# Two-layer mLSTM and RG-LRU trunk with cross-attention and PEER experts

A Trainium2 kernel in Tile, and a series of changes to it. Each change is traced through the code, then its result is given.

The kernel runs two layers over 256 tokens: a mixer (mLSTM, then RG-LRU) with cross-attention, followed by an expert layer that scores 128 by 128 experts. Every weight block listed in `plan` is loaded by `sync` into one of four `raw` slots and split into a high and a low F32R part in three `hl` slots, and `mm3` sums three products of these parts in PSUM. In `peer_layer`, `routing` selects 128 expert slots per token in slices between the first 64 `u_step` calls; one-hot matmuls then build the gate of each expert in `wp`, and `lo` and `hi` hold gate times activation for all experts. A last loop of 128 steps multiplies these coefficients with the `v` blocks into four PSUM banks, and `norm` adds the residual. The framework derives all semaphores from the reads and writes of each tile, and pool slots bound how far the engines run ahead.

## The inputs

The reference program's inputs, by name, type and shape:

~~~text
x: float32 [1, 256, 1024]
mem: float32 [1, 256, 1024]
mlstm_w_in: float32 [1, 1024, 3336]
mlstm_b_gates: float32 [1, 8]
mlstm_norm_g: float32 [1, 768]
rglru_w_in: float32 [1, 1024, 1792]
rglru_conv_w: float32 [1, 4, 768]
rglru_conv_b: float32 [1, 768]
rglru_w_a: float32 [1, 8, 96, 96]
rglru_b_a: float32 [1, 768]
rglru_w_x: float32 [1, 8, 96, 96]
rglru_b_x: float32 [1, 768]
rglru_lam: float32 [1, 768]
xattn_w_kv: float32 [2, 1024, 512]
w_out: float32 [2, 1024, 1024]
ln1_g: float32 [2, 1024]
ln1_b: float32 [2, 1024]
peer_w_q: float32 [2, 1024, 2048]
peer_subkeys: float32 [2, 2, 128, 128]
peer_u: float32 [2, 16384, 1024]
peer_v: float32 [2, 16384, 1024]
ln2_g: float32 [2, 1024]
ln2_b: float32 [2, 1024]
~~~

## The kernel

This version passes the check below.

~~~python
import math
from contextlib import ExitStack
import concourse.bass as bass
import concourse.tile as tile
from concourse import mybir
F32 = mybir.dt.float32
F32R = mybir.dt.float32r
F16 = mybir.dt.float16
I32 = mybir.dt.int32
U32 = mybir.dt.uint32
AF = mybir.ActivationFunctionType
ALU = mybir.AluOpType
AX = mybir.AxisListType
PSUM = bass.MemoryType.PSUM
P = 128
D = 1024
T = 256
DT = 8
ALPHA = 4.0 ** 0.25
EPS = 1e-5
GSCALE = 32768.0
N0 = 64
NEG = -1.0e30
SENT = -3.0e38
RAW_BUFS, HL_BUFS = 4, 3
POOL_COLS = 768
ROUTE_US = 1.6
CAND = [(0, 1, 16, 0), (1, 1, 8, 16), (2, 1, 5, 24), (3, 1, 4, 29), (4, 1, 3, 33), (5, 3, 2, 36), (8, 8, 1, 42)]
NCAND = 50
LO, HI, ALL = slice(0, 64), slice(64, 128), slice(0, 128)
KMAP = [[(0, 0, ALL)], [(0, 1, LO), (1, 1, HI)], [(1, 0, ALL)], [(2, 0, ALL)], [(2, 1, LO), (3, 1, HI)], [(3, 0, ALL)]]
class Trunk:
    def __init__(self, ctx, tc, A, out):
        self.ctx, self.tc, self.nc, self.A, self.out = ctx, tc, tc.nc, A, out
        pool = lambda name, bufs=1, **k: ctx.enter_context(tc.tile_pool(name=name, bufs=bufs, **k))
        self.const = pool("const")
        self.raw = pool("raw", RAW_BUFS)
        self.hl = pool("hl", HL_BUFS)
        self.small = pool("small", 2)
        self.psA = pool("psA", 6, space=PSUM)
        self.psB = pool("psB", 2, space=PSUM)
        self.items = []
        self.n_load = self.n_split = self.n_got = 0
        self.loaded, self.split = {}, {}
    def bankA(self):
        return self.psA.tile([P, 512], F32, name="bankA")
    def bankB(self):
        return self.psB.tile([P, 512], F32, name="bankB")
    def add(self, ap, n, dest=None, pool_cols=None):
        self.items.append((ap, n, dest, pool_cols))
    def pump(self, upto):
        nc = self.nc
        upto = min(upto, len(self.items))
        while self.n_split < upto:
            self.load_to(self.n_split + RAW_BUFS)
            i = self.n_split
            ap, n, dest, pc = self.items[i]
            r = self.loaded.pop(i)
            if dest is None:
                h = self.hl.tile([P, D], F32R, name="wH")[:, :n]
                l = self.hl.tile([P, D], F32R, name="wL")[:, :n]
            else:
                h, l = dest()
            nc.scalar.copy(h, r)
            k = min(n, self.pool_cols if pc is None else pc)
            if k:
                nc.gpsimd.tensor_sub(l[:, :k], r[:, :k], h[:, :k].bitcast(F32))
            if k < n:
                nc.vector.tensor_sub(l[:, k:], r[:, k:], h[:, k:].bitcast(F32))
            self.split[i] = (h, l)
            self.n_split += 1
        self.load_to(self.n_split + RAW_BUFS)
    def load_to(self, upto):
        while self.n_load < min(upto, len(self.items)):
            ap, n = self.items[self.n_load][:2]
            r = self.raw.tile([P, D], F32, name="raw")[:, :n]
            self.nc.sync.dma_start(r, ap)
            self.loaded[self.n_load] = r
            self.n_load += 1
    def next(self):
        i = self.n_got
        self.pump(i + HL_BUFS)
        self.n_got += 1
        return self.split.pop(i)
    pool_cols = POOL_COLS
    def mm3(self, out, sH, sL, mH, mL, start, stop):
        mm = self.nc.tensor.matmul
        mm(out, sH, mH, start=start, stop=False, skip_group_check=True)
        mm(out, sH, mL, start=False, stop=False, skip_group_check=True)
        mm(out, sL, mH, start=False, stop=stop, skip_group_check=True)
    def proj_t(self, ntile, mov):
        mH, mL = mov
        banks = [self.bankA() for _ in range((ntile + 1) // 2)]
        for dt in range(DT):
            h, l = self.next()
            for j in range(ntile):
                c = slice(j * P, (j + 1) * P)
                self.mm3(banks[j // 2][:, (j % 2) * T:(j % 2 + 1) * T], h[:, c], l[:, c],
                         mH[:, dt, :], mL[:, dt, :], dt == 0 and j % 2 == 0, dt == DT - 1)
        return banks
    def proj_n(self, splits, stat, order=range(DT)):
        sH, sL = stat
        banks = [[self.bankA() for _ in splits] for _ in range(2)]
        for n, dt in enumerate(order):
            h, l = self.next()
            for tt in range(2):
                t = slice(tt * P, (tt + 1) * P)
                c = 0
                for b, w in enumerate(splits):
                    self.mm3(banks[tt][b][:, :w], sH[:, dt, t], sL[:, dt, t], h[:, c:c + w], l[:, c:c + w],
                             n == 0, n == DT - 1)
                    c += w
        return banks
    def split_to(self, dH, dL, src):
        self.nc.scalar.copy(dH, src)
        self.nc.vector.tensor_sub(dL, src, dH.bitcast(F32))
    def fp32(self, out, lhsT, rhs, start=True, stop=True):
        self.nc.tensor.matmul(out, lhsT, rhs, start=start, stop=stop, skip_group_check=True)
    def constants(self):
        nc, A, c = self.nc, self.A, self.const
        self.xH = c.tile([P, DT, T], F32R, name="xH")
        self.xL = c.tile([P, DT, T], F32R, name="xL")
        self.x = c.tile([P, 2, D], F32, name="x")
        tmp = self.tc.tile_pool(name="setup", bufs=1)
        w = tmp.__enter__()
        ji = w.tile([P, P], I32, name="ji")
        nc.gpsimd.iota(ji, pattern=[[1, P]], base=0, channel_multiplier=-1)
        self.ident = c.tile([P, P], F32, name="ident")
        nc.vector.tensor_scalar(self.ident, ji, 0.0, None, op0=ALU.is_equal)
        self.maskn = c.tile([P, P], F32, name="maskn")
        nc.vector.tensor_scalar(self.maskn, ji, 0.0, NEG, op0=ALU.is_lt, op1=ALU.mult)
        fi = w.tile([P, P], I32, name="fi")
        nc.gpsimd.iota(fi, pattern=[[1, P]], base=0, channel_multiplier=0)
        self.iota4 = c.tile([P, P, 4], F16, name="iota4")
        nc.vector.tensor_copy(self.iota4, fi.unsqueeze(2).to_broadcast([P, P, 4]))
        self.iotaf = c.tile([P, 64], F32, name="iotaf")
        nc.vector.tensor_copy(self.iotaf, fi[:, :64])
        self.eps = c.tile([P, 1], F32, name="eps")
        nc.vector.memset(self.eps, EPS)
        tmp.__exit__(None, None, None)
    def norm(self, y, g_ap, b_ap, last):
        nc, tc, A = self.nc, self.tc, self.A
        with ExitStack() as ctx:
            w = ctx.enter_context(tc.tile_pool(name="ln", bufs=1))
            g = w.tile([P, D], F32, name="g")
            b = w.tile([P, D], F32, name="b")
            bc = lambda ap: bass.AP(tensor=ap.tensor, offset=ap.offset, ap=[[0, P], [1, D]])
            nc.scalar.dma_start(g, bc(g_ap))
            nc.scalar.dma_start(b, bc(b_ap))
            st = w.tile([P, 2, 2, 6], F32, name="st")
            mv = w.tile([P, 2, 2], F32, name="mv")
            rs = w.tile([P, 2], F32, name="rs")
            x = self.x
            for tt in range(2):
                for k in range(2):
                    xs = x[:, tt, k * 512:(k + 1) * 512]
                    nc.vector.scalar_tensor_tensor(xs, xs, ALPHA, y[tt][k], op0=ALU.mult, op1=ALU.add)
                    nc.vector.bn_stats(st[:, tt, k, :], xs)
                nc.vector.bn_aggr(mv[:, tt, :], st[:, tt].rearrange("p a b -> p (a b)"))
                nc.scalar.activation(rs[:, tt:tt + 1], mv[:, tt, 1:2], AF.Sqrt, bias=self.eps)
                nc.vector.reciprocal(rs[:, tt:tt + 1], rs[:, tt:tt + 1])
                for k in range(2):
                    ks = slice(k * 512, (k + 1) * 512)
                    xs = x[:, tt, ks]
                    nc.vector.tensor_scalar(xs, xs, mv[:, tt, 0:1], rs[:, tt:tt + 1], op0=ALU.subtract, op1=ALU.mult)
                    nc.vector.tensor_mul(xs, xs, g[:, ks])
                    nc.vector.tensor_add(xs, xs, b[:, ks])
                    if last:
                        nc.sync.dma_start(self.out[tt * P:(tt + 1) * P, ks], xs)
                        continue
                    p = self.bankA()
                    for j in range(4):
                        dt = 4 * k + j
                        nc.tensor.transpose(p[:, j * P:(j + 1) * P], x[:, tt, dt * P:(dt + 1) * P], self.ident)
                    t = slice(tt * P, (tt + 1) * P)
                    self.split_to(self.xH[:, 4 * k:4 * k + 4, t], self.xL[:, 4 * k:4 * k + 4, t],
                                  p.rearrange("p (a t) -> p a t", a=4))
    def mem_kv(self, w, layer):
        nc = self.nc
        kb, vb = self.bankA(), self.bankA()
        mH, mL = self.mem
        for c in range(4):
            h, l = self.next()
            for e in range(2):
                dt = 2 * c + e
                o = e * 512
                for j in range(2):
                    cs = slice(o + j * P, o + (j + 1) * P)
                    self.mm3(kb[:, j * T:(j + 1) * T], h[:, cs], l[:, cs], mH[:, dt, :], mL[:, dt, :],
                             dt == 0 and j == 0, dt == DT - 1)
                vs = slice(o + 256, o + 512)
                for m in range(2):
                    ms = slice(m * P, (m + 1) * P)
                    self.mm3(vb[:, m * T:(m + 1) * T], mH[:, dt, ms], mL[:, dt, ms], h[:, vs], l[:, vs],
                             dt == 0 and m == 0, dt == DT - 1)
        self.kmT = w.tile([P, 2, 2, T], F32, name="kmT")
        self.vm = w.tile([P, 2, 4, P], F32, name="vm")
        nc.gpsimd.memset(self.kmT, 0.0)
        nc.gpsimd.memset(self.vm, 0.0)
        v4 = vb.rearrange("p (m h d) -> p m h d", m=2, h=4)
        for e in range(2):
            es = slice(e * 64, (e + 1) * 64)
            nc.scalar.copy(self.kmT[es, e], kb[es, :].rearrange("p (a b) -> p a b", a=2))
            nc.scalar.copy(self.vm[:, :, e::2, es], v4[:, :, e::2, :])
    def xattn_scores(self, w, xqT):
        nc = self.nc
        self.pr = []
        for tt in range(2):
            pr = w.tile([P, 4, T], F32, name=f"pr{tt}")
            mx = w.tile([P, 4], F32, name=f"mx{tt}")
            sm = w.tile([P, 4], F32, name=f"sm{tt}")
            for hp in range(2):
                s = self.bankA()
                for e in range(2):
                    self.fp32(s[:, e * T:(e + 1) * T], xqT[:, hp, tt * P:(tt + 1) * P], self.kmT[:, e, hp, :])
                hs = slice(2 * hp, 2 * hp + 2)
                nc.vector.tensor_reduce(mx[:, hs], s.rearrange("p (a b) -> p a b", a=2), axis=AX.X, op=ALU.max)
                nc.vector.tensor_scalar(mx[:, hs], mx[:, hs], -0.125, None, op0=ALU.mult)
                for e in range(2):
                    h = 2 * hp + e
                    nc.scalar.activation(pr[:, h, :], s[:, e * T:(e + 1) * T], AF.Exp, bias=mx[:, h:h + 1],
                                         scale=0.125, accum_out=sm[:, h:h + 1])
            nc.vector.reciprocal(sm, sm)
            for h in range(4):
                nc.vector.tensor_scalar(pr[:, h, :], pr[:, h, :], sm[:, h:h + 1], None, op0=ALU.mult)
            self.pr.append(pr)
    def xattn_out(self, w):
        nc = self.nc
        for hp in range(2):
            o = self.bankB()
            for e in range(2):
                h = 2 * hp + e
                p = self.bankA()
                for m in range(2):
                    for tt in range(2):
                        nc.tensor.transpose(p[:, m * T + tt * P:m * T + (tt + 1) * P],
                                            self.pr[tt][:, h, m * P:(m + 1) * P], self.ident)
                pT = w.tile([P, 2, T], F32, name="pT", bufs=2)
                nc.vector.tensor_copy(pT.rearrange("p a b -> p (a b)"), p)
                for m in range(2):
                    self.fp32(o[:, :T], self.vm[:, m, h, :], pT[:, m, :], e == 0 and m == 0, e == 1 and m == 1)
            self.split_to(self.mixH[:, 6 + hp, :], self.mixL[:, 6 + hp, :], o[:, :T])
    def mem_dest(self, w):
        self.mem = (w.tile([P, DT, T], F32R, name="memH"), w.tile([P, DT, T], F32R, name="memL"))
    def flat(self, t, k):
        return t[:, 4 * k:4 * k + 4, :].rearrange("p a b -> p (a b)")
    def mlstm_layer(self):
        nc, tc, A = self.nc, self.tc, self.A
        with ExitStack() as ctx:
            w = ctx.enter_context(tc.tile_pool(name="mix0", bufs=1))
            self.mem_dest(w)
            self.mixH = w.tile([P, DT, T], F32R, name="mixH")
            self.mixL = w.tile([P, DT, T], F32R, name="mixL")
            bg = w.tile([4, 2], F32, name="bg")
            nc.scalar.dma_start(bg, A["b_gates"])
            nc.scalar.dma_start(self.x, A["x"])
            ng = w.tile([P, 768], F32, name="ng")
            ap = A["norm_g"]
            nc.scalar.dma_start(ng, bass.AP(tensor=ap.tensor, offset=ap.offset, ap=[[0, P], [1, 768]]))
            X = (self.xH, self.xL)
            si = w.tile([4, 4, P], I32, name="si")
            nc.gpsimd.iota(si, pattern=[[1, 4], [0, P]], base=0, channel_multiplier=-1)
            sel = w.tile([4, 4, P], F32, name="sel")
            nc.vector.tensor_scalar(sel, si, 0.0, None, op0=ALU.is_equal)
            self.next(), self.next()
            kg = self.proj_t(7, X)
            kT = w.tile([P, 4, 2, T], F32, name="kT")
            nc.gpsimd.memset(kT[:, :, 1, :], 0.0)
            for tl in range(6):
                src = kg[tl // 2][:, (tl % 2) * T:(tl % 2 + 1) * T]
                for h, part, rows in KMAP[tl]:
                    nc.scalar.activation(kT[rows, h, part, :], src[rows], AF.Copy, scale=192.0 ** -0.5)
            g2 = w.tile([4, 2, T], F32, name="g2")
            nc.scalar.activation(g2[:, 0, :], kg[3][0:4, :T], AF.Identity, bias=bg[:, 0:1])
            nc.scalar.activation(g2[:, 1, :], kg[3][32:36, :T], AF.Identity, bias=bg[:, 1:2])
            qx = self.proj_t(8, X)
            qT = w.tile([P, 8, T], F32, name="qT")
            for b in range(4):
                nc.scalar.copy(qT[:, 2 * b:2 * b + 2, :].rearrange("p a b -> p (a b)"), qx[b])
            ig, fg = g2[:, 0, :], g2[:, 1, :]
            gt = w.tile([4, 8, T], F32, name="gt")
            ab, e, wv, ln, nc_, lf, F, a = (gt[:, i, :] for i in range(8))
            nc.vector.scalar_tensor_tensor(ab, fg, -1.0, fg, op0=ALU.mult, op1=ALU.min)
            nc.scalar.activation(e, ab, AF.Exp)
            nc.vector.tensor_scalar(wv, e, 1.0, None, op0=ALU.add)
            nc.scalar.activation(ln, wv, AF.Ln)
            nc.vector.scalar_tensor_tensor(nc_, wv, -1.0, e, op0=ALU.add, op1=ALU.subtract)
            nc.vector.scalar_tensor_tensor(lf, fg, 0.0, ln, op0=ALU.min, op1=ALU.subtract)
            nc.vector.tensor_add(lf, lf, nc_)
            nc.vector.memset(ab, 1.0)
            nc.vector.tensor_tensor_scan(F, ab, lf, 0.0, op0=ALU.mult, op1=ALU.add)
            rt = w.tile([64, T], F32, name="rt")
            nc.vector.memset(rt, 0.0)
            nc.vector.tensor_sub(rt[0:4, :], ig, F)
            M = w.tile([4, T], F32, name="M")
            nc.vector.tensor_tensor_scan(M, rt[0:4, :], rt[0:4, :], 0.0, op0=ALU.max, op1=ALU.max)
            nc.vector.tensor_add(a, F, M)
            nc.vector.tensor_copy(rt[32:36, :], a)
            nc.vector.tensor_scalar(M, M, -1.0, None, op0=ALU.mult)
            self.next(), self.next()
            self.mem_kv(w, 0)
            vb = self.proj_n((512, 256), X)
            v1 = w.tile([P, 2, 4, 193], F32, name="v1")
            nc.vector.memset(v1[:, :, :, 192:193], 1.0)
            for tt in range(2):
                for h in range(4):
                    c0, c1 = h * 192, (h + 1) * 192
                    for b0, b1, bk in ((0, 512, 0), (512, 768, 1)):
                        s0, s1 = max(c0, b0), min(c1, b1)
                        if s0 < s1:
                            nc.vector.tensor_copy(v1[:, tt, h, s0 - c0:s1 - c0], vb[tt][bk][:, s0 - b0:s1 - b0])
            tp = self.bankB()
            for tt in range(2):
                nc.tensor.transpose(tp[:, tt * 64:(tt + 1) * 64], rt[:, tt * P:(tt + 1) * P], self.ident[:64, :64])
            tpv = tp[:, :128].rearrange("p (a b) -> p a b", a=2)
            ac = w.tile([P, 2, 4], F32, name="ac")
            em = w.tile([P, 2, 4], F32, name="em")
            nc.vector.tensor_copy(ac, tpv[:, :, 0:4])
            nc.scalar.activation(em, tpv[:, :, 32:36], AF.Exp, scale=-1.0)
            self.xattn_scores(w, qT[:, 6:8, :])
            pw = w.tile([P, 4, 384], F32, name="pw")
            for h in range(4):
                parts = [(part, tl) for tl in range(6) for hh, part, _ in KMAP[tl] if hh == h]
                S, W = self.bankA(), self.bankB()
                for n, (part, tl) in enumerate(parts):
                    self.fp32(S[:, 0:T], kT[:, h, part, 0:P], qT[:, tl, :], n == 0, n == 1)
                for n, (part, tl) in enumerate(parts):
                    self.fp32(S[:, T:384], kT[:, h, part, P:T], qT[:, tl, P:T], False, n == 1)
                self.fp32(W[:, 0:T], sel[:, h, :], M, True, False)
                self.fp32(W[:, 0:P], self.ident, self.maskn, False, True)
                self.fp32(W[:, T:384], sel[:, h, :], M[:, P:T], False, False)
                self.fp32(W[:, T:384], self.ident, self.maskn, False, True)
                nc.scalar.activation(pw[:, h, 0:T], W[:, 0:T], AF.Exp, bias=ac[:, 0, h:h + 1])
                nc.scalar.activation(pw[:, h, T:384], W[:, T:384], AF.Exp, bias=ac[:, 1, h:h + 1])
                nc.vector.tensor_mul(pw[:, h, :], pw[:, h, :], S[:, :384])
            ob = self.proj_n((512, 256), X)
            so = w.tile([P, 2, 768], F32, name="so")
            for tt in range(2):
                nc.scalar.activation(so[:, tt, :512], ob[tt][0], AF.Sigmoid)
                nc.scalar.activation(so[:, tt, 512:], ob[tt][1][:, :256], AF.Sigmoid)
                nc.gpsimd.tensor_mul(so[:, tt, :], so[:, tt, :], ng)
            nb = []
            st = w.tile([P, 2, 4, 6], F32, name="st0")
            mv = w.tile([P, 2, 4, 2], F32, name="mv0")
            dn = w.tile([P, 2, 4], F32, name="dn")
            for h in range(4):
                n = self.bankA()
                nb.append(n)
                self.fp32(n[:, 0:193], pw[:, h, 0:P], v1[:, 0, h, :], True, True)
                self.fp32(n[:, 256:449], pw[:, h, P:T], v1[:, 0, h, :], False, False)
                self.fp32(n[:, 256:449], pw[:, h, T:384], v1[:, 1, h, :], False, True)
                for tt in range(2):
                    nc.scalar.activation(dn[:, tt, h:h + 1], n[:, tt * 256 + 192:tt * 256 + 193], AF.Abs)
                    nc.vector.bn_stats(st[:, tt, h, :], n[:, tt * 256:tt * 256 + 192])
                    nc.vector.bn_aggr(mv[:, tt, h, :], st[:, tt, h, :])
            sc = w.tile([P, 2, 4], F32, name="sc")
            r2 = w.tile([P, 2, 4], F32, name="r2")
            nc.vector.tensor_max(dn, dn, em)
            nc.vector.reciprocal(dn, dn)
            nc.vector.tensor_mul(r2, mv[:, :, :, 1], dn)
            nc.vector.tensor_mul(r2, r2, dn)
            nc.scalar.activation(r2, r2, AF.Sqrt, bias=self.eps)
            nc.vector.reciprocal(r2, r2)
            nc.vector.tensor_mul(sc, r2, dn)
            hn = w.tile([P, 2, 768], F32, name="hn")
            self.xattn_out(w)
            for tt in range(2):
                for h in range(4):
                    cs = slice(h * 192, (h + 1) * 192)
                    nc.vector.tensor_scalar(hn[:, tt, cs], nb[h][:, tt * 256:tt * 256 + 192], mv[:, tt, h, 0:1],
                                            sc[:, tt, h:h + 1], op0=ALU.subtract, op1=ALU.mult)
                nc.vector.tensor_mul(hn[:, tt, :], hn[:, tt, :], so[:, tt, :])
            for b in range(3):
                p = self.bankA()
                for e_ in range(2):
                    for tt in range(2):
                        dt = 2 * b + e_
                        nc.tensor.transpose(p[:, e_ * T + tt * P:e_ * T + (tt + 1) * P],
                                            hn[:, tt, dt * P:(dt + 1) * P], self.ident)
                fl = lambda t: t[:, 2 * b:2 * b + 2, :].rearrange("p a b -> p (a b)")
                self.split_to(fl(self.mixH), fl(self.mixL), p)
            y = self.proj_n((512, 512), (self.mixH, self.mixL), (6, 7, 0, 1, 2, 3, 4, 5))
            self.norm(y, A["ln1_g"][0], A["ln1_b"][0], False)
    def rglru_layer(self):
        nc, tc, A = self.nc, self.tc, self.A
        with ExitStack() as ctx:
            w = ctx.enter_context(tc.tile_pool(name="mix1", bufs=1))
            self.mem_dest(w)
            self.mixH = w.tile([P, DT, T], F32R, name="mixH")
            self.mixL = w.tile([P, DT, T], F32R, name="mixL")
            cp = w.tile([P, 6, 8], F32, name="cp")
            nc.scalar.dma_start(cp, A["rg_par"])
            wb = w.tile([P, 28, P], F32, name="wb")
            nc.scalar.dma_start(wb, A["rg_blk"])
            X = (self.xH, self.xL)
            s6 = w.tile([P, 6, 6], F32, name="s6")
            ab, e, wv, ln, nn, c8 = (s6[:, i, :] for i in range(6))
            lam = cp[:, :, 7]
            nc.vector.scalar_tensor_tensor(ab, lam, -1.0, lam, op0=ALU.mult, op1=ALU.min)
            nc.scalar.activation(e, ab, AF.Exp)
            nc.vector.tensor_scalar(wv, e, 1.0, None, op0=ALU.add)
            nc.scalar.activation(ln, wv, AF.Ln)
            nc.vector.scalar_tensor_tensor(nn, wv, -1.0, e, op0=ALU.add, op1=ALU.subtract)
            nc.vector.tensor_sub(ln, ln, nn)
            nc.vector.tensor_scalar(ab, lam, -1.0, 0.0, op0=ALU.mult, op1=ALU.max)
            nc.vector.tensor_add(c8, ab, ln)
            nc.vector.tensor_scalar(c8, c8, -8.0, None, op0=ALU.mult)
            xr = self.proj_t(8, X)
            xp = w.tile([P, 6, T + 4], F32, name="xp")
            nc.vector.memset(xp[:, :, 0:4], 0.0)
            xqT = w.tile([P, 2, T], F32, name="xqT")
            xc = w.tile([P, 6, T], F32, name="xc")
            for i in range(6):
                ps = xr[i // 2][:, (i % 2) * T:(i % 2 + 1) * T]
                nc.scalar.copy(xp[:, i, 4:], ps)
                nc.scalar.activation(xc[:, i, :], ps, AF.Identity, bias=cp[:, i, 4:5], scale=cp[:, i, 3:4])
                for j in range(3):
                    nc.vector.scalar_tensor_tensor(xc[:, i, :], xp[:, i, 1 + j:1 + j + T], cp[:, i, j:j + 1],
                                                   xc[:, i, :], op0=ALU.mult, op1=ALU.add)
            nc.scalar.copy(xqT.rearrange("p a b -> p (a b)"), xr[3])
            gb = self.proj_t(6, X)
            gt = w.tile([P, 6, T], F32, name="gate")
            for b in range(3):
                nc.scalar.activation(gt[:, 2 * b:2 * b + 2, :].rearrange("p a b -> p (a b)"), gb[b], AF.Gelu)
            rr = w.tile([P, 2, 6, T], F32, name="rr")
            k = 0
            for co in range(6):
                b = self.bankA()
                cis = [ci for ci in range(6) if any(
                    max(96 * g, P * co) < min(96 * g + 96, P * co + P) and
                    max(96 * g, P * ci) < min(96 * g + 96, P * ci + P) for g in range(8))]
                for z in range(2):
                    for n, ci in enumerate(cis):
                        self.fp32(b[:, z * T:(z + 1) * T], wb[:, 2 * (k + n) + z, :], xc[:, ci, :],
                                  n == 0 and z == 0, n == len(cis) - 1)
                k += len(cis)
                for z in range(2):
                    nc.scalar.activation(rr[:, z, co, :], b[:, z * T:(z + 1) * T], AF.Sigmoid,
                                         bias=cp[:, co, 5 + z:6 + z])
            self.next(), self.next()
            self.mem_kv(w, 1)
            self.xattn_scores(w, xqT)
            aa = w.tile([P, 6, T], F32, name="aa")
            th = w.tile([P, 6, T], F32, name="th")
            for i in range(6):
                nc.vector.tensor_scalar(th[:, i, :], rr[:, 0, i, :], c8[:, i:i + 1], None, op0=ALU.mult)
            for i in range(6):
                nc.scalar.activation(aa[:, i, :], th[:, i, :], AF.Exp)
                nc.scalar.activation(th[:, i, :], th[:, i, :], AF.Tanh, scale=-1.0)
            for i in range(6):
                nc.gpsimd.tensor_mul(xc[:, i, :], xc[:, i, :], rr[:, 1, i, :])
                nc.vector.tensor_mul(rr[:, 0, i, :], aa[:, i, :], aa[:, i, :])
                nc.vector.scalar_tensor_tensor(th[:, i, :], rr[:, 0, i, :], 1.0, th[:, i, :],
                                               op0=ALU.add, op1=ALU.mult)
                nc.vector.tensor_scalar(th[:, i, :], th[:, i, :], 2.0e-35, None, op0=ALU.max)
                nc.scalar.activation(th[:, i, :], th[:, i, :], AF.Sqrt)
                nc.vector.tensor_mul(th[:, i, :], th[:, i, :], xc[:, i, :])
                nc.vector.tensor_tensor_scan(aa[:, i, :], aa[:, i, :], th[:, i, :], 0.0, op0=ALU.mult, op1=ALU.add)
                nc.vector.tensor_mul(gt[:, i, :], gt[:, i, :], aa[:, i, :])
                self.split_to(self.mixH[:, i, :], self.mixL[:, i, :], gt[:, i, :])
            self.xattn_out(w)
            y = self.proj_n((512, 512), (self.mixH, self.mixL), (6, 7, 0, 1, 2, 3, 4, 5))
            self.norm(y, A["ln1_g"][1], A["ln1_b"][1], False)
    def routing(self, w, tt, s):
        nc = self.nc
        sv = w.tile([P, 8, 2, 16], F32, name="sv")
        si = w.tile([P, 8, 2, 16], U32, name="sidx")
        tmp = w.tile([P, P], F32, name="tmp")
        def top16(src, val, idx, t):
            nc.vector.max(val[:, 0:8], src)
            nc.vector.max_index(idx[:, 0:8], val[:, 0:8], src)
            nc.vector.match_replace(t, val[:, 0:8], src, SENT)
            nc.vector.max(val[:, 8:16], t)
            nc.vector.max_index(idx[:, 8:16], val[:, 8:16], t)
        for h in range(8):
            for p in range(2):
                top16(s[:, 2 * h + p, :], sv[:, h, p, :], si[:, h, p, :], tmp)
                yield 1.1
        sf = w.tile([P, 8, 2, 16], F32, name="sf")
        nc.vector.tensor_copy(sf, si)
        nc.vector.tensor_scalar(sf[:, :, 0, :], sf[:, :, 0, :], 128.0, None, op0=ALU.mult)
        cand = w.tile([P, 8, NCAND], F32, name="cand")
        cid = w.tile([P, 8, NCAND], F32, name="cid")
        for src, dst in ((sv, cand), (sf, cid)):
            for a0, na, nb, o in CAND:
                dv = dst[:, :, o:o + na * nb].rearrange("p h (a b) -> p h a b", a=na)
                i0 = src[:, :, 0, a0:a0 + na].unsqueeze(3).to_broadcast([P, 8, na, nb])
                i1 = src[:, :, 1, 0:nb].unsqueeze(2).to_broadcast([P, 8, na, nb])
                nc.vector.tensor_add(dv, i0, i1)
            yield 1.2
        fv = w.tile([P, 8, 16], F32, name="fv")
        fi = w.tile([P, 8, 16], U32, name="fidx")
        for h in range(8):
            top16(cand[:, h, :], fv[:, h, :], fi[:, h, :], tmp[:, :NCAND])
            yield 0.7
        ff = w.tile([P, P], F32, name="ff")
        nc.vector.tensor_copy(ff, fi.rearrange("p a b -> p (a b)"))
        gw = w.tile([P, 8, 16], F32, name="gw")
        gsum = w.tile([P, 8], F32, name="gsum")
        nc.vector.tensor_sub(gw, fv, fv[:, :, 0:1].to_broadcast([P, 8, 16]))
        nc.scalar.activation(gw, gw, AF.Exp)
        nc.vector.tensor_reduce(gsum, gw, axis=AX.X, op=ALU.add)
        nc.vector.reciprocal(gsum, gsum)
        nc.vector.tensor_mul(gw, gw, gsum.unsqueeze(2).to_broadcast([P, 8, 16]))
        yield 1.0
        eid = w.tile([P, P], F32, name="eid")
        for h in range(8):
            for k in range(16):
                i = h * 16 + k
                nc.vector.scalar_tensor_tensor(tmp[:, :NCAND], self.iotaf[:, :NCAND], ff[:, i:i + 1], cid[:, h, :],
                                               op0=ALU.is_equal, op1=ALU.mult, accum_out=eid[:, i:i + 1])
                if k % 4 == 3:
                    yield 0.8
        ei = w.tile([P, P], I32, name="ei")
        e2 = w.tile([P, P], I32, name="e2")
        ef = w.tile([P, 2, P], F32, name="ef")
        nc.vector.tensor_copy(ei, eid)
        nc.vector.tensor_scalar(e2, ei, 7, None, op0=ALU.arith_shift_right)
        nc.vector.tensor_copy(ef[:, 0, :], e2)
        nc.vector.tensor_scalar(e2, ei, 127, None, op0=ALU.bitwise_and)
        nc.vector.tensor_copy(ef[:, 1, :], e2)
        yield 0.6
        p = self.bankB()
        t = slice(tt * P, (tt + 1) * P)
        nc.tensor.transpose(p[:, 0:P], ef[:, 0, :], self.ident)
        nc.tensor.transpose(p[:, P:2 * P], ef[:, 1, :], self.ident)
        nc.tensor.transpose(p[:, 2 * P:3 * P], gw.rearrange("p a b -> p (a b)"), self.ident)
        nc.vector.tensor_copy(self.i12T[:, :, t], p[:, 0:2 * P].rearrange("p (a b) -> p a b", a=2))
        gs = w.tile([P, P], F32, name="gs")
        nc.vector.tensor_scalar(gs, p[:, 2 * P:3 * P], GSCALE, None, op0=ALU.mult)
        nc.vector.tensor_copy(self.gT[:, 0, t], gs)
        nc.vector.tensor_sub(self.gT[:, 1, t], gs, self.gT[:, 0, t])
        yield 1.0
    def onehots(self, j):
        nc = self.nc
        oh = self.small.tile([P, 3, P, 4], F16, name="oh")
        eq = self.small.tile([P, P, 4], F16, name="eq", bufs=1)
        bc = lambda a: a[:, 4 * j:4 * j + 4].unsqueeze(1).to_broadcast([P, P, 4])
        nc.vector.tensor_tensor(oh[:, 0], self.iota4, bc(self.i12T[:, 0]), op=ALU.is_equal)
        nc.vector.tensor_tensor(eq, self.iota4, bc(self.i12T[:, 1]), op=ALU.is_equal)
        nc.vector.tensor_tensor(oh[:, 1], eq, bc(self.gT[:, 0]), op=ALU.mult)
        nc.vector.tensor_tensor(oh[:, 2], eq, bc(self.gT[:, 1]), op=ALU.mult)
        return oh
    def u_step(self):
        g = self.bankA()[:, :T]
        h, l = self.next()
        for dt in range(DT):
            c = slice(dt * P, (dt + 1) * P)
            self.mm3(g, h[:, c], l[:, c], self.xH[:, dt, :], self.xL[:, dt, :], dt == 0, dt == DT - 1)
        return g
    def finish(self, lo, hi, j, g, wp):
        nc = self.nc
        t0 = 4 * j
        nc.scalar.activation(hi[:, j, t0:], g[:, t0:], AF.Gelu)
        if t0:
            gl = self.small.tile([P, T], F32, name="gl", tag="c")
            nc.scalar.activation(gl[:, :t0], g[:, :t0], AF.Gelu)
            nc.vector.tensor_mul(hi[:, j, :t0], hi[:, j, :t0], gl[:, :t0])
        wv = wp.rearrange("p (t e) -> p e t", t=4)
        ts = slice(t0, t0 + 4)
        if j + 1 < P - N0:
            nc.scalar.activation(hi[:, j + 1:, ts], wv[:, N0 + j + 1:, :], AF.Copy, scale=1.0 / GSCALE)
        nc.vector.scalar_tensor_tensor(lo[:, :, ts], wv[:, :N0, :], 1.0 / GSCALE, lo[:, :, ts],
                                       op0=ALU.mult, op1=ALU.mult)
        nc.vector.scalar_tensor_tensor(hi[:, :j + 1, ts], wv[:, N0:N0 + j + 1, :], 1.0 / GSCALE,
                                       hi[:, :j + 1, ts], op0=ALU.mult, op1=ALU.mult)
    def peer_layer(self, layer):
        nc, tc, A = self.nc, self.tc, self.A
        with ExitStack() as ctx:
            wg = ctx.enter_context(tc.tile_pool(name=f"wglo{layer}", bufs=1))
            self.i12T = wg.tile([P, 2, T], F16, name="i12T")
            self.gT = wg.tile([P, 2, T], F16, name="gT")
            lo = wg.tile([P, N0, T], F32, name="wglo")
            self.pool_cols = POOL_COLS
            with ExitStack() as rctx:
                w = rctx.enter_context(tc.tile_pool(name=f"rt{layer}", bufs=1))
                sk = w.tile([P, 2, P], F32, name="sk")
                nc.scalar.dma_start(sk, A["skT"][layer])
                qT = w.tile([P, 16, T], F32, name="qT")
                for gq in range(2):
                    qb = self.proj_t(8, (self.xH, self.xL))
                    for b in range(4):
                        o = 8 * gq + 2 * b
                        nc.scalar.copy(qT[:, o:o + 2, :].rearrange("p a b -> p (a b)"), qb[b])
                ss = []
                for tt in range(2):
                    s = w.tile([P, 16, P], F32, name=f"s{tt}")
                    ss.append(s)
                    for q in range(4):
                        b = self.bankA()
                        for j in range(4):
                            hp = 4 * q + j
                            self.fp32(b[:, j * P:(j + 1) * P], qT[:, hp, tt * P:(tt + 1) * P], sk[:, hp % 2, :],
                                      True, True)
                        nc.scalar.copy(s[:, 4 * q:4 * q + 4, :].rearrange("p a b -> p (a b)"), b)
                def route():
                    for tt in range(2):
                        yield from self.routing(w, tt, ss[tt])
                r = route()
                prev = None
                for i in range(N0 + 1):
                    g = self.u_step() if i < N0 else None
                    if prev is not None:
                        nc.scalar.activation(lo[:, i - 1, :], prev, AF.Gelu)
                    prev = g
                    budget = ROUTE_US if i < N0 else 1e9
                    while budget > 0:
                        c = next(r, None)
                        if c is None:
                            break
                        budget -= c
            hi_p = ctx.enter_context(tc.tile_pool(name=f"wghi{layer}", bufs=1))
            hi = hi_p.tile([P, P - N0, T], F32, name="wghi")
            nj = P - N0
            oh = self.onehots(0)
            prev = None
            for j in range(nj + 1):
                cur = None
                if j < nj:
                    g = self.u_step()
                    wp = self.bankB()
                    for q in range(4):
                        qs = slice(q * P, (q + 1) * P)
                        for z in (1, 2):
                            nc.tensor.matmul(wp[:, qs], oh[:, 0, :, q], oh[:, z, :, q], start=z == 1, stop=z == 2,
                                             skip_group_check=True)
                    cur = (g, wp)
                if prev is not None:
                    self.finish(lo, hi, j - 1, *prev)
                prev = cur
                if j + 1 < nj:
                    oh = self.onehots(j + 1)
            self.pool_cols = 0
            y = [[self.bankA() for _ in range(2)] for _ in range(2)]
            def coef(i):
                src = lo[:, i, :] if i < N0 else hi[:, i - N0, :]
                cH = self.small.tile([P, T], F32R, name="cH")
                cL = self.small.tile([P, T], F32R, name="cL", tag="c")
                self.split_to(cH, cL, src)
                return cH, cL
            c = coef(0)
            for i in range(P):
                h, l = self.next()
                cH, cL = c
                if i + 1 < P:
                    c = coef(i + 1)
                for tt in range(2):
                    t = slice(tt * P, (tt + 1) * P)
                    for k in range(2):
                        ks = slice(k * 512, (k + 1) * 512)
                        self.mm3(y[tt][k], cH[:, t], cL[:, t], h[:, ks], l[:, ks], i == 0, i == P - 1)
            self.pool_cols = POOL_COLS
        self.norm(y, A["ln2_g"][layer], A["ln2_b"][layer], layer == 1)
    def plan(self):
        A = self.A
        xd = lambda t, k: (lambda: (self.flat(t()[0], k), self.flat(t()[1], k)))
        X = lambda: (self.xH, self.xL)
        M = lambda: self.mem
        for k in range(2):
            self.add(A["xT"][k], D, xd(X, k), 512)
        for name, n in (("w0kg", 896), ("w0qx", 1024)):
            for dt in range(DT):
                self.add(A[name][dt], n)
        def memkv(layer):
            for k in range(2):
                self.add(A["memT"][k], D, xd(M, k))
            for c in range(4):
                self.add(A["wkv"][layer, c], D)
        def tail(layer):
            for dt in (6, 7, 0, 1, 2, 3, 4, 5):
                self.add(A["w_out"][layer, dt], D)
            for g in range(2):
                for dt in range(DT):
                    self.add(A["w_q"][layer, g, dt], D)
            for i in range(P):
                self.add(A["u"][layer, i], D)
            for i in range(P):
                self.add(A["v"][layer, :, i, :], D)
        memkv(0)
        for name, n in (("w0v", 768), ("w0o", 768)):
            for dt in range(DT):
                self.add(A[name][dt], n)
        tail(0)
        for name, n in (("w1x", 1024), ("w1g", 768)):
            for dt in range(DT):
                self.add(A[name][dt], n)
        memkv(1)
        tail(1)
    def build(self):
        nc = self.nc
        with self.tc.manual_schedule():
            self.constants()
            self.plan()
            self.mlstm_layer()
            self.peer_layer(0)
            self.rglru_layer()
            self.peer_layer(1)
def tile_trunk(tc, A, out):
    with ExitStack() as ctx:
        Trunk(ctx, tc, A, out).build()
def layout(inp):
    import numpy as np
    a = {k: np.asarray(v) for k, v in inp.items()}
    c = np.ascontiguousarray
    o = {}
    rows = lambda w: w.reshape(DT, P, w.shape[-1])
    o["x"] = c(a["x"][0].reshape(2, P, D).transpose(1, 0, 2))
    tr = lambda z: c(z.reshape(T, 2, 4, P).transpose(1, 3, 2, 0).reshape(2, P, D))
    o["xT"] = tr(a["x"][0])
    o["memT"] = tr(a["mem"][0])
    w = a["mlstm_w_in"][0]
    W = 768
    q, k, v, og, g, xq = np.split(w, [W, 2 * W, 3 * W, 4 * W, 4 * W + 8], axis=1)
    z = np.zeros((D, 28), w.dtype)
    o["w0kg"] = c(rows(np.concatenate([k, g[:, :4], z, g[:, 4:], z, z, z, np.zeros((D, 8), w.dtype)], axis=1)))
    o["w0qx"] = c(rows(np.concatenate([q, xq], axis=1)))
    o["w0v"], o["w0o"] = c(rows(v)), c(rows(og))
    o["b_gates"] = c(a["mlstm_b_gates"][0].reshape(2, 4).T)
    o["norm_g"] = a["mlstm_norm_g"][0]
    w = a["rglru_w_in"][0]
    gate, xr, xq = np.split(w, [W, 2 * W], axis=1)
    o["w1x"], o["w1g"] = c(rows(np.concatenate([xr, xq], axis=1))), c(rows(gate))
    col = lambda t: t.reshape(6, P).T
    o["rg_par"] = c(np.stack([col(a["rglru_conv_w"][0, j]) for j in range(4)] +
                             [col(a[n][0]) for n in ("rglru_conv_b", "rglru_b_a", "rglru_b_x", "rglru_lam")], axis=2))
    blk = []
    full = []
    for n in ("rglru_w_a", "rglru_w_x"):
        f = np.zeros((W, W), w.dtype)
        for i in range(8):
            f[96 * i:96 * i + 96, 96 * i:96 * i + 96] = a[n][0, i]
        full.append(f)
    for co in range(6):
        for ci in range(6):
            if any(max(96 * i, P * co) < min(96 * i + 96, P * co + P) and
                   max(96 * i, P * ci) < min(96 * i + 96, P * ci + P) for i in range(8)):
                for f in full:
                    blk.append(f[P * ci:P * ci + P, P * co:P * co + P])
    o["rg_blk"] = c(np.stack(blk, axis=1))
    o["wkv"] = c(a["xattn_w_kv"].reshape(2, 4, 2, P, 512).transpose(0, 1, 3, 2, 4).reshape(2, 4, P, D))
    o["w_out"] = a["w_out"].reshape(2, DT, P, D)
    o["w_q"] = c(a["peer_w_q"].reshape(2, DT, P, 2, D).transpose(0, 3, 1, 2, 4))
    o["skT"] = c(a["peer_subkeys"].transpose(0, 3, 1, 2))
    o["u"] = c(a["peer_u"].reshape(2, P, P, DT, P).transpose(0, 2, 4, 3, 1).reshape(2, P, P, D))
    o["v"] = a["peer_v"].reshape(2, P, P, D)
    for n in ("ln1_g", "ln1_b", "ln2_g", "ln2_b"):
        o[n] = a[n]
    return o
def kernel(**inputs):
    import numpy as _np
    import concourse.bacc as _bacc
    import concourse.tile as _tile
    from concourse import mybir as _mybir
    from concourse.bass_utils import run_bass_kernel_spmd as _run
    nc = _bacc.Bacc("TRN2", target_bir_lowering=False, num_devices=1)
    arrays, args = {}, {}
    for name, a in layout(inputs).items():
        a = _np.ascontiguousarray(a)
        arrays[f"in_{name}_dram"] = a
        args[name] = nc.dram_tensor(f"in_{name}_dram", a.shape, _mybir.dt.from_np(a.dtype), kind="ExternalInput").ap()
    out = nc.dram_tensor("out_0_dram", (T, D), F32, kind="ExternalOutput").ap()
    with _tile.TileContext(nc) as tc:
        tile_trunk(tc, args, out)
    r = _run(nc, [arrays], core_ids=[0])
    return r.results[0]["out_0_dram"].reshape(1, T, D)
~~~

## The check

Each version is built for the chip and then run in the instruction-level simulator with its race detector on. The run must end, and the outputs must be finite and agree with the reference within bounds. A version can fail by a data race (a PSUM bank conflict among them), a semaphore race, a deadlock, NaN or inf, wrong values, a read of memory that it has not written, or a refusal by the build. The simulator fills memory that was never written with NaN and refuses most reads of bytes that still belong to an earlier tile. Tile gives a tile its slot at its first write; tiles of one tag take their slots in the order in which the code first writes them, while other ready work may be reordered; a deadlock over slots is found when the kernel is built.

## Change 1, to the kernel above

This one passes the check and is taken as given; a later change starts from it.

~~~diff
--- before.py
+++ after.py
@@ -526,10 +526,11 @@
         nc.tensor.transpose(p[:, P:2 * P], ef[:, 1, :], self.ident)
         nc.tensor.transpose(p[:, 2 * P:3 * P], gw.rearrange("p a b -> p (a b)"), self.ident)
         nc.vector.tensor_copy(self.i12T[:, :, t], p[:, 0:2 * P].rearrange("p (a b) -> p a b", a=2))
-        gs = w.tile([P, P], F32, name="gs")
-        nc.vector.tensor_scalar(gs, p[:, 2 * P:3 * P], GSCALE, None, op0=ALU.mult)
-        nc.vector.tensor_copy(self.gT[:, 0, t], gs)
-        nc.vector.tensor_sub(self.gT[:, 1, t], gs, self.gT[:, 0, t])
+        g16 = w.tile([P, P], F16, name="g16")
+        nc.vector.tensor_scalar(self.gT[:, 1, t], p[:, 2 * P:3 * P], GSCALE, None, op0=ALU.mult)
+        nc.vector.tensor_copy(g16, self.gT[:, 1, t])
+        nc.vector.tensor_copy(self.gT[:, 0, t], g16)
+        nc.vector.tensor_sub(self.gT[:, 1, t], self.gT[:, 1, t], self.gT[:, 0, t])
         yield 1.0
     def onehots(self, j):
         nc = self.nc
~~~

## Change 2, to the kernel above

~~~diff
--- before.py
+++ after.py
@@ -609,27 +609,37 @@
                         if c is None:
                             break
                         budget -= c
+                for _ in r:
+                    pass
             hi_p = ctx.enter_context(tc.tile_pool(name=f"wghi{layer}", bufs=1))
             hi = hi_p.tile([P, P - N0, T], F32, name="wghi")
             nj = P - N0
             oh = self.onehots(0)
-            prev = None
-            for j in range(nj + 1):
-                cur = None
-                if j < nj:
-                    g = self.u_step()
-                    wp = self.bankB()
-                    for q in range(4):
-                        qs = slice(q * P, (q + 1) * P)
-                        for z in (1, 2):
-                            nc.tensor.matmul(wp[:, qs], oh[:, 0, :, q], oh[:, z, :, q], start=z == 1, stop=z == 2,
-                                             skip_group_check=True)
-                    cur = (g, wp)
-                if prev is not None:
-                    self.finish(lo, hi, j - 1, *prev)
-                prev = cur
+            for j in range(nj):
+                g = self.u_step()
+                t0 = 4 * j
+                wp = self.bankB()
+                for q in range(4):
+                    qs = slice(q * P, (q + 1) * P)
+                    nc.tensor.matmul(wp[:, qs], oh[:, 0, q, :], oh[:, 1, q, :], start=True, stop=False,
+                                     skip_group_check=True)
+                    nc.tensor.matmul(wp[:, qs], oh[:, 0, q, :], oh[:, 2, q, :], start=False, stop=True,
+                                     skip_group_check=True)
                 if j + 1 < nj:
                     oh = self.onehots(j + 1)
+                nc.scalar.activation(hi[:, j, t0:], g[:, t0:], AF.Gelu)
+                if t0:
+                    gl = self.small.tile([P, T], F32, name="gl", tag="c")
+                    nc.scalar.activation(gl[:, :t0], g[:, :t0], AF.Gelu)
+                    nc.vector.tensor_mul(hi[:, j, :t0], hi[:, j, :t0], gl[:, :t0])
+                wv = wp.rearrange("p (t e) -> p e t", t=4)
+                ts = slice(t0, t0 + 4)
+                nc.vector.scalar_tensor_tensor(lo[:, :, ts], wv[:, :N0, :], 1.0 / GSCALE, lo[:, :, ts],
+                                               op0=ALU.mult, op1=ALU.mult)
+                nc.vector.scalar_tensor_tensor(hi[:, :j + 1, ts], wv[:, N0:N0 + j + 1, :], 1.0 / GSCALE,
+                                               hi[:, :j + 1, ts], op0=ALU.mult, op1=ALU.mult)
+                if j + 1 < nj:
+                    nc.scalar.activation(hi[:, j + 1:, ts], wv[:, N0 + j + 1:, :], AF.Copy, scale=1.0 / GSCALE)
             self.pool_cols = 0
             y = [[self.bankA() for _ in range(2)] for _ in range(2)]
             def coef(i):
~~~

The change inlines `finish` into the expert loop without its one-step lag, moves the `AF.Copy` into `hi` last, indexes `oh` as `oh[:, z, q, :]`, and drains `r` explicitly. Two things are to be checked: whether `hi[:, j, :t0]` is written by earlier steps before `tensor_mul` reads it, and whether `oh[:, 0, q, :]` matches the layout `onehots` gives and the width of `wp[:, qs]`.

In step `j` the `AF.Copy` line writes `hi[:, j + 1:, ts]`, that is every row above `j` in columns `4 * j` to `4 * j + 3`. Row `j` has therefore received columns 0 to `4 * j - 1` from steps 0 to `j - 1`, which is exactly `:t0`. Those copies stand earlier in the code, so the tracked dependency orders them before `tensor_mul`; step 0 has `t0` equal to 0 and skips the multiply. The first place holds.

`onehots` still allocates `oh` as `[P, 3, P, 4]`: axis 2 holds 128 expert indices and axis 3 the four tokens. `oh[:, 0, q, :]` fixes one expert index and keeps four tokens, so it is a 128 by 4 operand. A matmul computes `lhsT.T @ rhs`, so this one produces 4 output partitions, while `wp[:, qs]` has 128.

The moving operand `oh[:, 1, q, :]` is also only 4 columns wide against 128. The first such matmul, at `j` 0 and `q` 0 of layer 0, already disagrees in partitions, and the build refuses it.

Verdict: the build refuses it.

Result: the version was refused by the build.

~~~text
AssertionError: matmul output partition dimension mismatch: expected 4 (lhsT free dimension), but got 128
  line 773, in kernel: tile_trunk(tc, args, out)
  line 710, in tile_trunk: Trunk(ctx, tc, A, out).build()
  line 705, in build: self.peer_layer(0)
  line 624, in peer_layer: nc.tensor.matmul(wp[:, qs], oh[:, 0, q, :], oh[:, 1, q, :], start=True, stop=False,
~~~

## Change 3, on top of change 1

~~~diff
--- before.py
+++ after.py
@@ -131,8 +131,8 @@
         nc.vector.tensor_scalar(self.maskn, ji, 0.0, NEG, op0=ALU.is_lt, op1=ALU.mult)
         fi = w.tile([P, P], I32, name="fi")
         nc.gpsimd.iota(fi, pattern=[[1, P]], base=0, channel_multiplier=0)
-        self.iota4 = c.tile([P, P, 4], F16, name="iota4")
-        nc.vector.tensor_copy(self.iota4, fi.unsqueeze(2).to_broadcast([P, P, 4]))
+        self.iota16 = c.tile([P, P], F16, name="iota16")
+        nc.vector.tensor_copy(self.iota16, fi)
         self.iotaf = c.tile([P, 64], F32, name="iotaf")
         nc.vector.tensor_copy(self.iotaf, fi[:, :64])
         self.eps = c.tile([P, 1], F32, name="eps")
@@ -534,13 +534,15 @@
         yield 1.0
     def onehots(self, j):
         nc = self.nc
-        oh = self.small.tile([P, 3, P, 4], F16, name="oh")
-        eq = self.small.tile([P, P, 4], F16, name="eq", bufs=1)
-        bc = lambda a: a[:, 4 * j:4 * j + 4].unsqueeze(1).to_broadcast([P, P, 4])
-        nc.vector.tensor_tensor(oh[:, 0], self.iota4, bc(self.i12T[:, 0]), op=ALU.is_equal)
-        nc.vector.tensor_tensor(eq, self.iota4, bc(self.i12T[:, 1]), op=ALU.is_equal)
-        nc.vector.tensor_tensor(oh[:, 1], eq, bc(self.gT[:, 0]), op=ALU.mult)
-        nc.vector.tensor_tensor(oh[:, 2], eq, bc(self.gT[:, 1]), op=ALU.mult)
+        oh = self.small.tile([P, 3, 4, P], F16, name="oh")
+        for q in range(4):
+            t = 4 * j + q
+            ts = slice(t, t + 1)
+            nc.vector.tensor_scalar(oh[:, 0, q, :], self.iota16, self.i12T[:, 0, ts], None, op0=ALU.is_equal)
+            nc.vector.tensor_scalar(oh[:, 1, q, :], self.iota16, self.i12T[:, 1, ts], self.gT[:, 0, ts],
+                                    op0=ALU.is_equal, op1=ALU.mult)
+            nc.vector.tensor_scalar(oh[:, 2, q, :], self.iota16, self.i12T[:, 1, ts], self.gT[:, 1, ts],
+                                    op0=ALU.is_equal, op1=ALU.mult)
         return oh
     def u_step(self):
         g = self.bankA()[:, :T]
@@ -549,22 +551,6 @@
             c = slice(dt * P, (dt + 1) * P)
             self.mm3(g, h[:, c], l[:, c], self.xH[:, dt, :], self.xL[:, dt, :], dt == 0, dt == DT - 1)
         return g
-    def finish(self, lo, hi, j, g, wp):
-        nc = self.nc
-        t0 = 4 * j
-        nc.scalar.activation(hi[:, j, t0:], g[:, t0:], AF.Gelu)
-        if t0:
-            gl = self.small.tile([P, T], F32, name="gl", tag="c")
-            nc.scalar.activation(gl[:, :t0], g[:, :t0], AF.Gelu)
-            nc.vector.tensor_mul(hi[:, j, :t0], hi[:, j, :t0], gl[:, :t0])
-        wv = wp.rearrange("p (t e) -> p e t", t=4)
-        ts = slice(t0, t0 + 4)
-        if j + 1 < P - N0:
-            nc.scalar.activation(hi[:, j + 1:, ts], wv[:, N0 + j + 1:, :], AF.Copy, scale=1.0 / GSCALE)
-        nc.vector.scalar_tensor_tensor(lo[:, :, ts], wv[:, :N0, :], 1.0 / GSCALE, lo[:, :, ts],
-                                       op0=ALU.mult, op1=ALU.mult)
-        nc.vector.scalar_tensor_tensor(hi[:, :j + 1, ts], wv[:, N0:N0 + j + 1, :], 1.0 / GSCALE,
-                                       hi[:, :j + 1, ts], op0=ALU.mult, op1=ALU.mult)
     def peer_layer(self, layer):
         nc, tc, A = self.nc, self.tc, self.A
         with ExitStack() as ctx:
@@ -598,39 +584,46 @@
                     for tt in range(2):
                         yield from self.routing(w, tt, ss[tt])
                 r = route()
-                prev = None
-                for i in range(N0 + 1):
-                    g = self.u_step() if i < N0 else None
-                    if prev is not None:
-                        nc.scalar.activation(lo[:, i - 1, :], prev, AF.Gelu)
-                    prev = g
-                    budget = ROUTE_US if i < N0 else 1e9
+                for i in range(N0):
+                    g = self.u_step()
+                    nc.scalar.activation(lo[:, i, :], g, AF.Gelu)
+                    budget = 2.0
                     while budget > 0:
                         c = next(r, None)
                         if c is None:
                             break
                         budget -= c
+                for _ in r:
+                    pass
             hi_p = ctx.enter_context(tc.tile_pool(name=f"wghi{layer}", bufs=1))
             hi = hi_p.tile([P, P - N0, T], F32, name="wghi")
             nj = P - N0
             oh = self.onehots(0)
-            prev = None
-            for j in range(nj + 1):
-                cur = None
-                if j < nj:
-                    g = self.u_step()
-                    wp = self.bankB()
-                    for q in range(4):
-                        qs = slice(q * P, (q + 1) * P)
-                        for z in (1, 2):
-                            nc.tensor.matmul(wp[:, qs], oh[:, 0, :, q], oh[:, z, :, q], start=z == 1, stop=z == 2,
-                                             skip_group_check=True)
-                    cur = (g, wp)
-                if prev is not None:
-                    self.finish(lo, hi, j - 1, *prev)
-                prev = cur
+            for j in range(nj):
+                g = self.u_step()
+                t0 = 4 * j
+                wp = self.bankB()
+                for q in range(4):
+                    qs = slice(q * P, (q + 1) * P)
+                    nc.tensor.matmul(wp[:, qs], oh[:, 0, q, :], oh[:, 1, q, :], start=True, stop=False,
+                                     skip_group_check=True)
+                    nc.tensor.matmul(wp[:, qs], oh[:, 0, q, :], oh[:, 2, q, :], start=False, stop=True,
+                                     skip_group_check=True)
                 if j + 1 < nj:
                     oh = self.onehots(j + 1)
+                nc.scalar.activation(hi[:, j, t0:], g[:, t0:], AF.Gelu)
+                if t0:
+                    gl = self.small.tile([P, T], F32, name="gl", tag="c")
+                    nc.scalar.activation(gl[:, :t0], g[:, :t0], AF.Gelu)
+                    nc.vector.tensor_mul(hi[:, j, :t0], hi[:, j, :t0], gl[:, :t0])
+                wv = wp.rearrange("p (t e) -> p e t", t=4)
+                ts = slice(t0, t0 + 4)
+                nc.vector.scalar_tensor_tensor(lo[:, :, ts], wv[:, :N0, :], 1.0 / GSCALE, lo[:, :, ts],
+                                               op0=ALU.mult, op1=ALU.mult)
+                nc.vector.scalar_tensor_tensor(hi[:, :j + 1, ts], wv[:, N0:N0 + j + 1, :], 1.0 / GSCALE,
+                                               hi[:, :j + 1, ts], op0=ALU.mult, op1=ALU.mult)
+                if j + 1 < nj:
+                    nc.scalar.activation(hi[:, j + 1:, ts], wv[:, N0 + j + 1:, :], AF.Copy, scale=1.0 / GSCALE)
             self.pool_cols = 0
             y = [[self.bankA() for _ in range(2)] for _ in range(2)]
             def coef(i):
~~~

The change builds `oh` as `[P, 3, 4, P]` with `tensor_scalar` over `iota16`, inlines `finish`, and removes the one-step lag from both expert loops. Two things are to be checked: whether F16 columns of `i12T` and `gT` serve as scalar operands giving the same one-hot values, and whether every element of `hi` is written before `tensor_mul` or `scalar_tensor_tensor` reads it.

`self.iota16` holds 0 to 127 and `self.i12T` holds indices in the same range, all exact in F16. Each `ts` slice is a `[P, 1]` scalar; the Trainium skill, page "VectorE: DVE Perf Modes", says that it is read at its own dtype and that two in one instruction must share a dtype. Both `i12T` and `gT` are F16. `is_equal` gives 0 or 1, so its product with an F16 gate is that gate or 0, as `eq` times the gate was. `oh[:, 0, q, :]` is 128 wide for token `4 * j + q`, which fits `wp[:, qs]`, and `for _ in r` ends the routing before `onehots(0)`.

Row `j` of `hi` gets columns below `t0 = 4 * j` from the `AF.Copy` of steps 0 to `j - 1`, before `tensor_mul` reads them. Columns from `t0` on come from the `AF.Gelu` of step `j`. The `scalar_tensor_tensor` reads rows 0 to `j` at `ts`; row `r` was filled from column `4 * r` at step `r`, and `4 * r` is at most `4 * j`. After 64 steps all 256 columns hold gate times activation.

Verdict: it passes the check.

Result: the version passed the check.

## Change 4, on top of change 3

~~~diff
--- before.py
+++ after.py
@@ -24,7 +24,6 @@
 SENT = -3.0e38
 RAW_BUFS, HL_BUFS = 4, 3
 POOL_COLS = 768
-ROUTE_US = 1.6
 CAND = [(0, 1, 16, 0), (1, 1, 8, 16), (2, 1, 5, 24), (3, 1, 4, 29), (4, 1, 3, 33), (5, 3, 2, 36), (8, 8, 1, 42)]
 NCAND = 50
 LO, HI, ALL = slice(0, 64), slice(64, 128), slice(0, 128)
@@ -496,12 +495,12 @@
         ff = w.tile([P, P], F32, name="ff")
         nc.vector.tensor_copy(ff, fi.rearrange("p a b -> p (a b)"))
         gw = w.tile([P, 8, 16], F32, name="gw")
-        gsum = w.tile([P, 8], F32, name="gsum")
+        gs = w.tile([P, 8], F32, name="gs")
         nc.vector.tensor_sub(gw, fv, fv[:, :, 0:1].to_broadcast([P, 8, 16]))
         nc.scalar.activation(gw, gw, AF.Exp)
-        nc.vector.tensor_reduce(gsum, gw, axis=AX.X, op=ALU.add)
-        nc.vector.reciprocal(gsum, gsum)
-        nc.vector.tensor_mul(gw, gw, gsum.unsqueeze(2).to_broadcast([P, 8, 16]))
+        nc.vector.tensor_reduce(gs, gw, axis=AX.X, op=ALU.add)
+        nc.vector.reciprocal(gs, gs)
+        nc.vector.tensor_mul(gw, gw, gs.unsqueeze(2).to_broadcast([P, 8, 16]))
         yield 1.0
         eid = w.tile([P, P], F32, name="eid")
         for h in range(8):
@@ -555,8 +554,8 @@
         nc, tc, A = self.nc, self.tc, self.A
         with ExitStack() as ctx:
             wg = ctx.enter_context(tc.tile_pool(name=f"wglo{layer}", bufs=1))
-            self.i12T = wg.tile([P, 2, T], F16, name="i12T")
-            self.gT = wg.tile([P, 2, T], F16, name="gT")
+            self.i12T = wg.tile([P, 2, T], F32, name="i12T")
+            self.gT = wg.tile([P, 2, T], F32, name="gT")
             lo = wg.tile([P, N0, T], F32, name="wglo")
             self.pool_cols = POOL_COLS
             with ExitStack() as rctx:
~~~

The change makes `i12T` and `gT` F32 tiles, renames `gsum` to `gs` in `routing`, and deletes the constant `ROUTE_US`. Two things are to be checked: whether all tiles live beside `lo` and `hi` fit in a partition with the wider `i12T` and `gT`, and whether `onehots` still produces correct F16 values in `oh` from F32 scalar operands.

In KiB per partition, `const` holds `xH`, `xL` and `x` at 8 each, `ident` and `maskn` at 0.5 each, `iota16` and `iotaf` at 0.25 each, and `eps` padded to 0.03: 25.53. `raw` is 4 slots of 4, `hl` is 6 of 4. `small` has `oh` at 3, `cH` at 1 and the shared tag `c` at 1, with two slots each: 10. `lo` is 64, and `i12T` and `gT` are now 2 each. With 64 for `hi` the sum is 207.53. The Trainium skill, page "SBUF — State Buffer", gives about 208 usable, and the `rt` pool is closed before `hi` opens, so all fits.

`i12T` holds integers 0 to 127, so comparing them with `iota16` is exact, and all scalars of each `tensor_scalar` are F32. `gT[:, 0, t]` is copied from the F16 tile `g16`, so it enters `oh[:, 1]` unchanged. `gT[:, 1, t]` is now the true F32 remainder, at most 8 for a scaled gate up to 32768, and `oh[:, 2]` rounds it once. The tag `gs` names one `[P, 8]` tile, and no line uses `ROUTE_US`.

Verdict: it passes the check.

Result: the version passed the check.

## Change 5, on top of change 3

~~~diff
--- before.py
+++ after.py
@@ -24,7 +24,6 @@
 SENT = -3.0e38
 RAW_BUFS, HL_BUFS = 4, 3
 POOL_COLS = 768
-ROUTE_US = 1.6
 CAND = [(0, 1, 16, 0), (1, 1, 8, 16), (2, 1, 5, 24), (3, 1, 4, 29), (4, 1, 3, 33), (5, 3, 2, 36), (8, 8, 1, 42)]
 NCAND = 50
 LO, HI, ALL = slice(0, 64), slice(64, 128), slice(0, 128)
@@ -496,12 +495,12 @@
         ff = w.tile([P, P], F32, name="ff")
         nc.vector.tensor_copy(ff, fi.rearrange("p a b -> p (a b)"))
         gw = w.tile([P, 8, 16], F32, name="gw")
-        gsum = w.tile([P, 8], F32, name="gsum")
+        gs = w.tile([P, 8], F32, name="gs")
         nc.vector.tensor_sub(gw, fv, fv[:, :, 0:1].to_broadcast([P, 8, 16]))
         nc.scalar.activation(gw, gw, AF.Exp)
-        nc.vector.tensor_reduce(gsum, gw, axis=AX.X, op=ALU.add)
-        nc.vector.reciprocal(gsum, gsum)
-        nc.vector.tensor_mul(gw, gw, gsum.unsqueeze(2).to_broadcast([P, 8, 16]))
+        nc.vector.tensor_reduce(gs, gw, axis=AX.X, op=ALU.add)
+        nc.vector.reciprocal(gs, gs)
+        nc.vector.tensor_mul(gw, gw, gs.unsqueeze(2).to_broadcast([P, 8, 16]))
         yield 1.0
         eid = w.tile([P, P], F32, name="eid")
         for h in range(8):
@@ -555,8 +554,8 @@
         nc, tc, A = self.nc, self.tc, self.A
         with ExitStack() as ctx:
             wg = ctx.enter_context(tc.tile_pool(name=f"wglo{layer}", bufs=1))
-            self.i12T = wg.tile([P, 2, T], F16, name="i12T")
-            self.gT = wg.tile([P, 2, T], F16, name="gT")
+            self.i12T = wg.tile([P, 2, T], F32, name="i12T")
+            self.gT = wg.tile([P, 2, T], F32, name="gT")
             lo = wg.tile([P, N0, T], F32, name="wglo")
             self.pool_cols = POOL_COLS
             with ExitStack() as rctx:
@@ -629,7 +628,7 @@
             def coef(i):
                 src = lo[:, i, :] if i < N0 else hi[:, i - N0, :]
                 cH = self.small.tile([P, T], F32R, name="cH")
-                cL = self.small.tile([P, T], F32R, name="cL", tag="c")
+                cL = self.small.tile([P, T], F32R, name="cL")
                 self.split_to(cH, cL, src)
                 return cH, cL
             c = coef(0)
@@ -684,6 +683,7 @@
         nc = self.nc
         with self.tc.manual_schedule():
             self.constants()
+            self.maskT = self.maskn
             self.plan()
             self.mlstm_layer()
             self.peer_layer(0)
~~~

The change makes `i12T` and `gT` F32, gives `cL` its own tag instead of sharing `c` with `gl`, renames `gsum`, deletes `ROUTE_US`, and adds the alias `maskT`. Two things are to be checked: whether `onehots` writes correct F16 values into `oh` from F32 scalars, and whether the slots of `small` fit in SBUF together with `lo`, `hi`, `i12T` and `gT`.

`self.i12T` holds integers 0 to 127, which compare exactly with `iota16` whether stored in F16 or F32. `gT[:, 0, t]` is copied from the F16 tile `g16`, so its product with 0 or 1 enters `oh[:, 1]` unchanged. `gT[:, 1, t]` is the remainder, at most 8 for a scaled gate up to 32768, and `oh[:, 2]` rounds it once to F16. All scalars of each instruction are F32, so the values are right.

`small` is opened in `__init__` with two slots per tag and stays open throughout. Its tags are now `oh` at 3 KiB, `cH`, `cL` and `c` (for `gl`) at 1 KiB each: 12 KiB, although `gl` and `cL` serve different loops. `const` takes 25.53, `raw` 16, `hl` 24, and the `wglo` pool 64 for `lo` plus 4 for `i12T` and `gT`. That is 145.53 KiB before `hi`.

The Trainium skill, page "SBUF — State Buffer", leaves about 208 KiB usable per partition. Some 62.5 KiB remain, while the `wghi` pool needs 64 * 256 * 4 bytes, which is 64 KiB. `maskT` is only an alias and takes nothing. The pool cannot be placed.

Verdict: the build refuses it.

Result: the version was refused by the build.

~~~text
ValueError: Not enough space for pool "wghi0" with 64 kb per partition, max_allocated=0 in MemoryType.SB. There was 62.3125 kb per partition left
  Pool allocated at kernel.py:597
  line 757, in kernel: tile_trunk(tc, args, out)
  line 693, in tile_trunk: with ExitStack() as ctx:
~~~

## Change 6, on top of change 3

~~~diff
--- before.py
+++ after.py
@@ -24,7 +24,6 @@
 SENT = -3.0e38
 RAW_BUFS, HL_BUFS = 4, 3
 POOL_COLS = 768
-ROUTE_US = 1.6
 CAND = [(0, 1, 16, 0), (1, 1, 8, 16), (2, 1, 5, 24), (3, 1, 4, 29), (4, 1, 3, 33), (5, 3, 2, 36), (8, 8, 1, 42)]
 NCAND = 50
 LO, HI, ALL = slice(0, 64), slice(64, 128), slice(0, 128)
@@ -212,7 +211,8 @@
             for hp in range(2):
                 s = self.bankA()
                 for e in range(2):
-                    self.fp32(s[:, e * T:(e + 1) * T], xqT[:, hp, tt * P:(tt + 1) * P], self.kmT[:, e, hp, :])
+                    ps = slice(e * 64, (e + 1) * 64)
+                    self.fp32(s[:, e * T:(e + 1) * T], xqT[ps, hp, tt * P:(tt + 1) * P], self.kmT[ps, hp, :])
                 hs = slice(2 * hp, 2 * hp + 2)
                 nc.vector.tensor_reduce(mx[:, hs], s.rearrange("p (a b) -> p a b", a=2), axis=AX.X, op=ALU.max)
                 nc.vector.tensor_scalar(mx[:, hs], mx[:, hs], -0.125, None, op0=ALU.mult)
@@ -496,12 +496,12 @@
         ff = w.tile([P, P], F32, name="ff")
         nc.vector.tensor_copy(ff, fi.rearrange("p a b -> p (a b)"))
         gw = w.tile([P, 8, 16], F32, name="gw")
-        gsum = w.tile([P, 8], F32, name="gsum")
+        gs = w.tile([P, 8], F32, name="gs")
         nc.vector.tensor_sub(gw, fv, fv[:, :, 0:1].to_broadcast([P, 8, 16]))
         nc.scalar.activation(gw, gw, AF.Exp)
-        nc.vector.tensor_reduce(gsum, gw, axis=AX.X, op=ALU.add)
-        nc.vector.reciprocal(gsum, gsum)
-        nc.vector.tensor_mul(gw, gw, gsum.unsqueeze(2).to_broadcast([P, 8, 16]))
+        nc.vector.tensor_reduce(gs, gw, axis=AX.X, op=ALU.add)
+        nc.vector.reciprocal(gs, gs)
+        nc.vector.tensor_mul(gw, gw, gs.unsqueeze(2).to_broadcast([P, 8, 16]))
         yield 1.0
         eid = w.tile([P, P], F32, name="eid")
         for h in range(8):
@@ -555,8 +555,8 @@
         nc, tc, A = self.nc, self.tc, self.A
         with ExitStack() as ctx:
             wg = ctx.enter_context(tc.tile_pool(name=f"wglo{layer}", bufs=1))
-            self.i12T = wg.tile([P, 2, T], F16, name="i12T")
-            self.gT = wg.tile([P, 2, T], F16, name="gT")
+            self.i12T = wg.tile([P, 2, T], F32, name="i12T")
+            self.gT = wg.tile([P, 2, T], F32, name="gT")
             lo = wg.tile([P, N0, T], F32, name="wglo")
             self.pool_cols = POOL_COLS
             with ExitStack() as rctx:
~~~

The change has `xattn_scores` multiply 64-partition slices of `xqT` and `kmT`, makes `i12T` and `gT` F32, renames `gsum` to `gs`, and deletes `ROUTE_US`. Two things are to be checked: whether `self.kmT[ps, hp, :]` selects the intended head's keys in a shape that fits `s`, and whether the wider `i12T` and `gT` fit in SBUF beside `lo` and `hi`.

`mem_kv` allocates `self.kmT` as `[P, 2, 2, T]`, and `nc.scalar.copy(self.kmT[es, e], ...)` shows that axis 1 is the half `e` and axis 2 the head pair. `self.kmT[ps, hp, :]` supplies three indices for four axes: `hp` lands on the half axis, `:` on the pair axis, and the last axis is kept whole. The operand is 64 partitions by 2 by 256, so it streams 512 columns. The output `s[:, e * T:(e + 1) * T]` has 256. The stationary slice `xqT[ps, hp, ...]` is 64 by 128 and agrees with the output's 128 partitions, so the free size is what fails, at the first `fp32` call that `mlstm_layer` reaches in `xattn_scores`.

A second fault lies in the same index: where `hp` differs from `e`, rows `ps` of that half hold only the zeros of the `memset`. Shapes are checked while the kernel is built, so the size mismatch is met before any value exists.

The wider `i12T` and `gT` do fit: 25.53 for `const`, 16, 24, 10, 68 and 64 sum to 207.53 KiB, under about 208 usable. The build refuses the matmul.

Verdict: the build refuses it.

Result: the version was refused by the build.

~~~text
AssertionError: matmul output free dimension mismatch: expected 512 (rhs free dimension), but got 256
  line 688, in build: self.mlstm_layer()
  line 320, in mlstm_layer: self.xattn_scores(w, qT[:, 6:8, :])
  line 215, in xattn_scores: self.fp32(s[:, e * T:(e + 1) * T], xqT[ps, hp, tt * P:(tt + 1) * P], self.kmT[ps, hp, :])
  line 117, in fp32: self.nc.tensor.matmul(out, lhsT, rhs, start=start, stop=stop, skip_group_check=True)
~~~
